# Decoder layer: gated recurrence, short convolution, cross-attention, mixture of experts

A Trainium2 kernel in raw Bass, and a series of changes to it. Each change is traced through the code, then its result is given.

The kernel runs one layer over 256 prompt tokens and 8 samples of 4 tokens, with one instruction stream per engine and explicit semaphores. The sync engine streams weight and cache tiles into the 8 slots of `ring`, and for the experts into 12 slots made of `ring`, `more_slots` and `kv_stage`; `tile_used` says when the tensor engine is done with a tile. The tensor engine works in units that alternate between two halves of PSUM: `unit_done` counts its finished events, which `EVENT` numbers, and `half_free` counts the release of a half, by two for each unit that used it. The vector engine routes the tokens, writes `loops` and `expert_of`, and announces them through `jobs_ready`. The expert phase is a loop of `n_loops` pairs of jobs and one last pair, followed by the final norm and the store of `y`.

## The inputs

The reference program's inputs, by name, type and shape:

~~~text
x_prompt: float32 [1, 256, 2048]
x_sample: float32 [8, 4, 2048]
state_rglru_h: float32 [1, 8, 1024]
state_rglru_conv: float32 [1, 8, 3, 1024]
state_sconv: float32 [1, 8, 2, 1024]
cache_mem_k: float32 [1, 8, 256, 4, 512]
cache_mem_v: float32 [1, 8, 256, 4, 512]
mem_prompt: float32 [1, 256, 2048]
norm_mix: float32 [1, 2048]
w_in: float32 [1, 2048, 5120]
rg_conv_w: float32 [1, 4, 1024]
rg_conv_b: float32 [1, 1024]
rg_w_a: float32 [1, 16, 64, 64]
rg_b_a: float32 [1, 1024]
rg_w_x: float32 [1, 16, 64, 64]
rg_b_x: float32 [1, 1024]
rg_lambda: float32 [1, 1024]
sc_conv_w: float32 [1, 3, 1024]
norm_rg_out: float32 [1, 1024]
norm_sc_out: float32 [1, 1024]
w_out: float32 [1, 2048, 2048]
norm_xattn: float32 [1, 2048]
norm_mem: float32 [1, 2048]
xa_w_q: float32 [1, 2048, 2048]
xa_w_k: float32 [1, 2048, 2048]
xa_w_v: float32 [1, 2048, 2048]
xa_w_o: float32 [1, 2048, 2048]
norm_moe: float32 [1, 2048]
router_group_w: float32 [1, 2048, 4]
router_group_b: float32 [1, 4]
router_expert_w: float32 [1, 2048, 16]
router_expert_b: float32 [1, 16]
expert_w_gate: float32 [1, 16, 2048, 512]
expert_w_up: float32 [1, 16, 2048, 512]
expert_w_down: float32 [1, 16, 512, 2048]
norm_final: float32 [2048]
~~~

## The kernel

This version passes the check below. Parts that the changes do not touch are left out, as marked.

~~~python
import math
from contextlib import ExitStack
import numpy as np
import concourse.bass as bass
from concourse import mybir
ALU = mybir.AluOpType
ACT = mybir.ActivationFunctionType
AX = mybir.AxisListType
F32 = mybir.dt.float32
I32 = mybir.dt.int32
P = 128
D = 2048
DB = D // P
TP = 256
NB, ST = 8, 4
T = TP + NB * ST
RG = D // 2
GB = RG // P
CW, SW = 4, 3
NM = 256
NH = 4
HB = DB // NH
NG, EG = 4, 4
NE = NG * EG
TOP_K = 2
FF = D // 4
EPS = 1e-6
RG_C = 8.0
SCALE = 1.0 / math.sqrt(D // NH)
XP = TP + NB * (CW - 1 + ST) + CW - 1
XO = XP - (CW - 1)
UP = TP + NB * (SW - 1 + ST) + SW - 1
UO = UP - (SW - 1)
SLOTS = 8
TW = 512
KT = 4
C = 64
NJ = 2 * -(-((TOP_K * T + NE * (C - 1)) // C) // 2)
NOWHERE = 1000
ROWS, _r = {}, 0
for _n, _c in (("norm_mix", 2), ("norm_xattn", 2), ("norm_mem", 2), ("norm_moe", 2), ("rg_conv_w", CW),
               ("rg_conv_b", 1), ("rg_b_a", 1), ("rg_b_x", 1), ("rg_lambda", 1), ("sc_conv_w", SW),
               ("norm_rg_out", 1), ("norm_sc_out", 1), ("state_rglru_conv", NB * (CW - 1)),
               ("state_rglru_h", NB), ("state_sconv", NB * (SW - 1)), ("norm_final", 2)):
    ROWS[_n] = _r
    _r += _c
NROWS = _r
S_CONV, S_H, S_SC = 0, (1 + NB) * (CW - 1), (1 + NB) * CW
NSTATE = S_SC + (1 + NB) * (SW - 1)
PE_EVENTS, MOE_SLOTS = 7, 12
NX = NJ - NE
TILE, _t = {}, 0
for _n, _c in (("w_in", 32), ("w_last", 8), ("w_k", 16), ("w_v", 16), ("w_out", 16), ("w_q", 16), ("keys_0", 2),
               ("attention", 4 * NB), ("prompt_v", 2), ("w_o", 16), ("moe", 24)):
    TILE[_n] = _t
    _t += _c
UNIT, _u = {}, 0
for _n, _c in (("x", 3), ("mem", 2), ("pack", 1), ("x_stat", 1), ("mem_stat", 1), ("w_in", 8), ("gates", 2),
               ("w_last", 2), ("gates_b", 2),
               ("w_k", 4), ("mix_stat", 1), ("w_v", 4), ("states", 1), ("w_out", 4), ("xattn_stat", 1), ("w_q", 4),
               ("keys_0", 2), ("sample", 5 * NB), ("prompt", 7), ("w_o", 4), ("moe_stat", 1), ("router", 1), ("logits", 1), ("h_tok", 3),
               ("places", 1), ("final_stat", 1), ("y", 3)):
    UNIT[_n] = _u
    _u += _c
EVENT, _e = {}, 0
for _n, _c in (("x", 3), ("mem", 2), ("pack", 1), ("x_stat", 2), ("mem_stat", 2), ("gates", 4), ("mix_stat", 2),
               ("states", 1), ("xattn_stat", 2), ("sample", 2 * NB), ("prompt", 6), ("moe_stat", 2), ("router", 1), ("logits", 1),
               ("h_tok", 3), ("places", 1), ("pick_0", 1), ("moe", 6), ("final_stat", 2), ("y", 3)):
    EVENT[_n] = _e
    _e += _c
class Count:
    def __init__(self, sem):
        self.sem, self.n, self.i, self.per = sem, 0, None, 0
    def tick(self, ins, by=1):
        ins.then_inc(self.sem, by)
        self.n += by
        return ins
    def value(self, n=None):
        n = self.n if n is None else n
        return n if self.i is None else n + self.i * self.per
    def enter(self, i, per):
        self.i, self.per, self.start = i, per, self.n
    def leave_dynamic(self, times):
        assert self.n - self.start == self.per, (self.n - self.start, self.per)
        self.n, self.i = self.start, times
    def leave(self, times):
        assert self.n - self.start == self.per, (self.n - self.start, self.per)
        self.n = self.start + times * self.per
        self.i = None
def build(nc, a, o):
    ctx = ExitStack()
    with ctx:
        def sb(name, shape, dt=F32):
            return ctx.enter_context(nc.sbuf_tensor(name, shape, dt))
        def sem(name):
            return ctx.enter_context(nc.semaphore(name))
        ring = sb("ring", [P, SLOTS, KT * TW])
        xT = sb("xT", [P, DB, T])
        hT = sb("hT", [P, DB, T])
        mT = sb("mT", [P, DB, NM])
        kv_stage = sb("kv_stage", [P, 2, 2, TW])
# ... lines 102 to 119 left out
        A = sb("A", [P, 17100])
        def cut(at, *shape):
            n = math.prod(shape)
            v = A[:, at:at + n]
            if len(shape) == 2:
                v = v.rearrange("p (a b) -> p a b", b=shape[1])
            if len(shape) == 3:
                v = v.rearrange("p (a b c) -> p a b c", b=shape[1], c=shape[2])
            return v, at + n
# ... lines 129 to 137 left out
        HG = GB // 2
# ... lines 139 to 172 left out
        A = A_all
        h_tok, at = cut(0, 2, D)
        h_sam, at = cut(at, TW)
        pick, at = cut(at, 3, 2 * C)
# ... lines 177 to 182 left out
        y_nat = ring[:, 0:3, :]
        moe_slots = [ring[:, (TILE["moe"] + n) % SLOTS, :] for n in range(SLOTS)] + [more_slots[:, n, :] for n in range(3)]
        moe_slots.append(kv_stage[:, :, :, :].rearrange("p a b c -> p (a b c)"))
        states_nat = kv_stage[:, :, :, :].rearrange("p a b c -> p (a b c)")[:, 0:RG]
        ps = ctx.enter_context(nc.psum_tensor("ps", [P, 8, 512], F32))
# ... lines 188 to 204 left out
        kv_stored = [sem("kv_stored0"), sem("kv_stored1")]
        states_ready, states_stored = sem("states_ready"), sem("states_stored")
        max_ready, probs_scaled = sem("max_ready"), sem("probs_scaled")
        gate_in, gate_exp, mask_ready, jobs_ready = map(sem, ("gate_in", "gate_exp", "mask_ready", "jobs_ready"))
        pick_ready, silu_ready = sem("pick_ready"), sem("silu_ready")
        y_stored = sem("y_stored")
        moe_loaded = [sem(f"moe_loaded{n}") for n in range(MOE_SLOTS)]
        h_rep_ready = sem("h_rep_ready")
        place_out, act_out, product_out, low_banks_out, high_banks_out = map(
            sem, ("place_out", "act_out", "product_out", "low_banks_out", "high_banks_out"))
        def G(n, w=4):
            return gt[:, :, 4 * n:4 * n + w]
        def gates_unit(h, n):
            return UNIT[("gates", "gates_b")[h]] + n
        def gain(name, b):
            return vec[:, b % GB, ROWS[name] + b // GB:ROWS[name] + b // GB + 1]
        def plus(n, i, per):
            return n if i is None else n + i * per
        def start_unit(pe, u, i=None, per=0):
            if u >= 2:
                pe.wait_ge(half_free[u % 2], plus(2 * (u // 2), i, per))
        def read_out(eng, u, i=None, per=0):
            eng.wait_ge(half_free[u % 2], plus(2 * (u // 2) + 2, i, per))
        def after_event(eng, e, i=None, per=0):
            eng.wait_ge(unit_done, plus(e + 1, i, per))
        def after_tile(eng, t, i=None, per=0):
            eng.wait_ge(tile_used, plus(t + 1, i, per))
        def bank(u, b):
            return ps[:, 4 * (u % 2) + b, :]
        def half(u, n=T, banks=4):
            return ps[:, 4 * (u % 2):4 * (u % 2) + banks, 0:n]
        def from_banks(u, n=P):
            return ps[:, 4 * (u % 2):4 * (u % 2) + 4, :].rearrange("p b (k n) -> p b k n", k=4)[:, :, :, 0:n]
        def quads(x):
            return x.rearrange("p (b k) n -> p b k n", k=4)
        def wait_tile(pe, t, i=None, per=8):
            pe.wait_ge(ring_loaded[t % SLOTS], plus(16 * (t // SLOTS + 1), i, 16 * per // SLOTS))
        def tile_of(t):
            return ring[:, t % SLOTS, :].rearrange("p (k n) -> p k n", k=KT)
        def moe_tile(m):
            return moe_slots[m % MOE_SLOTS]
        def wait_moe_tile(pe, m, i=None):
            pe.wait_ge(moe_loaded[m % MOE_SLOTS], plus(16 * (m // MOE_SLOTS + 1), i, 32))
        def sample_cols(x, lead, per):
            return x.rearrange("p (b t) -> p b t", t=lead + ST)[:, :, lead + ST - per:]
        def tiles_of(w):
            return w.rearrange("(g k p) m -> g p k m", k=KT, p=P)
        w_in, w_out, w_q, w_k, w_v, w_o = (tiles_of(a[n][0]) for n in (
            "w_in", "w_out", "xa_w_q", "xa_w_k", "xa_w_v", "xa_w_o"))
        e_gate = a["expert_w_gate"][0].rearrange("e (p g k) f -> e g p k f", k=KT, p=P)
        e_up = a["expert_w_up"][0].rearrange("e (p g k) f -> e g p k f", k=KT, p=P)
        e_down = a["expert_w_down"][0].rearrange("e (k p) m -> e p k m", p=P)
        cache = [a[n][0].rearrange("b (c p) h d -> b c p (h d)", p=P) for n in ("cache_mem_k", "cache_mem_v")]
        mem_out = [o[n][0].rearrange("b (c p) h d -> p (b c) (h d)", p=P) for n in ("p_mem_k", "p_mem_v")]
        block = ctx.enter_context(nc.Block())
        @block.sync
        def _(sp):
            sp.dma_start(x_nat[:, 0:2, :], a["x_prompt"][0].rearrange("(c p) d -> p c d", p=P)).then_inc(x_loaded, 16)
            sp.dma_start(x_nat[0:NB * ST, 2, :], a["x_sample"].rearrange("b t d -> (b t) d")).then_inc(x_loaded, 16)
            for name, rows in (("norm_mix", 2), ("norm_xattn", 2), ("norm_mem", 2), ("norm_moe", 2), ("rg_conv_w", CW),
                               ("rg_conv_b", 1), ("rg_b_a", 1), ("rg_b_x", 1), ("rg_lambda", 1), ("sc_conv_w", SW),
                               ("norm_rg_out", 1), ("norm_sc_out", 1), ("state_rglru_conv", NB * (CW - 1)),
                               ("state_rglru_h", NB), ("state_sconv", NB * (SW - 1)), ("norm_final", 2)):
                src = a[name]
                if name == "norm_final":
                    src = src.rearrange("(r c) -> r c", c=RG)
                elif name.startswith("norm") and rows == 2:
                    src = src[0].rearrange("(r c) -> r c", c=RG)
                elif name in ("state_rglru_conv", "state_sconv"):
                    src = src[0].rearrange("b r c -> (b r) c")
                elif len(src.shape) == 3:
                    src = src[0]
                sp.dma_start(pack[ROWS[name]:ROWS[name] + rows, :], src).then_inc(pack_loaded, 16)
            sp.dma_start(mem_nat[:, :, :], a["mem_prompt"][0].rearrange("(c p) d -> p c d", p=P)).then_inc(mem_loaded, 16)
            sp.wait_ge(wbd_zeroed, 1)
            for n, name in enumerate(("rg_w_a", "rg_w_x")):
                for e in range(2):
                    src = a[name][0].rearrange("(b two) i j -> two i b j", two=2)[e]
                    sp.dma_start(wbd[64 * e:64 * e + 64, n, :, 64 * e:64 * e + 64], src).then_inc(wbd_loaded, 16)
            sp.wait_ge(wr_zeroed, 1)
            sp.dma_start(wr[:, :, 0:NG], a["router_group_w"][0].rearrange("(b p) g -> p b g", p=P)).then_inc(wr_loaded, 16)
            sp.dma_start(wr[:, :, NG:NG + NE], a["router_expert_w"][0].rearrange("(b p) g -> p b g", p=P)).then_inc(wr_loaded, 16)
            sp.dma_start(rbias[:, 0:NG], a["router_group_b"][0].partition_broadcast(P)).then_inc(wr_loaded, 16)
            sp.dma_start(rbias[:, NG:], a["router_expert_b"][0].partition_broadcast(P)).then_inc(wr_loaded, 16)
            def load_tile(t, dst, src, i=None, per=8):
                if t >= SLOTS:
                    v = t - SLOTS + 1
                    sp.wait_ge(tile_used, v if i is None else v + i * per)
                sp.dma_start(dst, src).then_inc(ring_loaded[t % SLOTS], 16)
            def load_matrix(name, w, pairs):
                if name == "w_in":
                    for j in range(8):
                        load_tile(j, tile_of(j), w[j % 4, :, :, TW * (j // 4):TW * (j // 4) + TW])
                first = 1 if name == "w_in" else 0
                with sp.Fori(first, pairs) as i:
                    for j in range(8):
                        t = TILE[name] + j
                        v = t - SLOTS + 1
                        sp.wait_ge(tile_used, v + i * 8)
                        sp.dma_start(tile_of(t), w[j % 4, :, :, bass.ds(i * (2 * TW) + TW * (j // 4), TW)]
                                     ).then_inc(ring_loaded[t % SLOTS], 16)
            load_matrix("w_in", w_in, 5)
            load_matrix("w_k", w_k, 2)
            load_matrix("w_v", w_v, 2)
            load_matrix("w_out", w_out, 2)
            load_matrix("w_q", w_q, 2)
            def cache_tiles(t, n, j, i=None):
                for c in range(2):
                    src = cache[n][bass.ds(j, 1), c].rearrange("o p f -> (o p) f")
                    load_tile(t + c, ring[:, (t + c) % SLOTS, :], src, i)
            def prompt_tiles(t, n):
                for c in range(2):
                    load_tile(t + c, ring[:, (t + c) % SLOTS, :], mem_out[n][:, c, :])
            t = TILE["attention"]
            cache_tiles(TILE["keys_0"], 0, 0)
            with sp.Fori(0, NB // 2 - 1) as i:
                for s in range(2):
                    cache_tiles(t + 4 * s, 0, i * 2 + (s + 1), i)
                    cache_tiles(t + 4 * s + 2, 1, i * 2 + s, i)
            cache_tiles(t + 4 * NB - 8, 0, NB - 1)
            cache_tiles(t + 4 * NB - 6, 1, NB - 2)
            sp.wait_ge(kv_stored[0], 16 * 4)
            sp.wait_ge(kv_stored[1], 16 * 4)
            prompt_tiles(t + 4 * NB - 4, 0)
            cache_tiles(t + 4 * NB - 2, 1, NB - 1)
            prompt_tiles(TILE["prompt_v"], 1)
            load_matrix("w_o", w_o, 2)
            def moe_load(m, src, i=None, table=False):
                if m >= MOE_SLOTS:
                    if table:
                        sp.wait_ge(jobs_ready, 2)
                    sp.wait_ge(tile_used, plus(TILE["moe"] + m - MOE_SLOTS + 1, i, 24))
                elif m < SLOTS:
                    sp.wait_ge(tile_used, TILE["moe"] - SLOTS + m + 1)
                else:
                    sp.wait_ge(tile_used, TILE["w_o"])
                    if m == MOE_SLOTS - 1:
                        sp.wait_ge(states_stored, 16 * 6)
                sp.dma_start(moe_tile(m), src).then_inc(moe_loaded[m % MOE_SLOTS], 16)
            def branch_tiles(e, m, tiles, i=None):
                for j in tiles:
                    src = (e_gate, e_up)[j % 2][bass.ds(e, 1), j // 2].rearrange("o p k f -> (o p) (k f)")
                    moe_load(m + j, src, i)
            def down_tiles(experts, m, i=None):
                for j in range(8):
                    moe_load(m + j, e_down[bass.ds(experts[j % 2], 1), :, j // 2].rearrange("o p m -> (o p) m"), i,
                             table=(j < 2))
            branch_tiles(0, 0, range(8))
            branch_tiles(1, 8, range(4))
            sp.wait_ge(jobs_ready, 2)
            def expert(g):
                return sp.value_load(expert_of[0:1, bass.ds(g, 1)], min_val=0, max_val=NE - 1)
            n_loops = sp.value_load(loops[0:1, 0:1], min_val=NE // 2 - 1, max_val=NJ // 2 - 1)
            with sp.Fori(0, n_loops) as i:
                experts = [expert(i * 2 + n) for n in range(4)]
                branch_tiles(experts[1], 8, range(4, 8), i)
                down_tiles(experts, 16, i)
                branch_tiles(experts[2], 24, range(8), i)
                branch_tiles(experts[3], 32, range(4), i)
            experts = [expert(n_loops * 2 + n) for n in range(2)]
            branch_tiles(experts[1], 8, range(4, 8), n_loops)
            down_tiles(experts, 16, n_loops)
            for c in range(3):
                read_out(sp, UNIT["y"] + c)
                if c < 2:
                    sp.dma_start(o["y_prompt"][0, c * P:(c + 1) * P, :], y_nat[:, c, :]).then_inc(y_stored, 16)
                else:
                    sp.dma_start(o["y_sample"].rearrange("b t d -> (b t) d"), y_nat[0:NB * ST, 2, :]
                                 ).then_inc(y_stored, 16)
            sp.wait_ge(y_stored, 16 * 3)
        @block.gpsimd
        def _(pool):
            nc.gpsimd.memset(wbd[:, :, :, :].rearrange("p a b c -> p (a b c)"), 0.0).then_inc(wbd_zeroed, 1)
            nc.gpsimd.memset(wr[:, :, :], 0.0).then_inc(wr_zeroed, 1)
            nc.gpsimd.memset(ident[:, :], 0.0).then_inc(pool_step, 1)
            pool.wait_ge(pool_step, 1)
            nc.gpsimd.affine_select(out=ident[:, :], in_=ident[:, :], compare_op=ALU.not_equal, fill=1.0, base=0,
                                    pattern=[[-1, P]], channel_multiplier=1).then_inc(consts_set, 1)
            nc.gpsimd.memset(mean_d[:, :], 1.0 / (32 * D)).then_inc(consts_set, 1)
            nc.gpsimd.memset(mean_g[:, :], 1.0 / (32 * RG)).then_inc(consts_set, 1)
            nc.gpsimd.memset(ones[:, :], 1.0).then_inc(consts_set, 1)
            nc.gpsimd.memset(consts[:, 0:1], EPS).then_inc(consts_set, 1)
            nc.gpsimd.memset(consts[:, 1:2], -0.5).then_inc(consts_set, 1)
            pool.wait_ge(consts_set, 6)
            nc.gpsimd.affine_select(out=before[:, :], in_=ones[:, :], compare_op=ALU.is_gt, fill=0.0, base=0,
                                    pattern=[[1, P]], channel_multiplier=-1).then_inc(consts_set, 1)
            nc.gpsimd.iota(place_iota[:, :, :], pattern=[[0, 2], [1, C]], base=0, channel_multiplier=0,
                           allow_small_or_imprecise_dtypes=True).then_inc(consts_set, 1)
            nc.gpsimd.affine_select(out=seq_select[:, :], in_=ones[:, 0:NH * NB], compare_op=ALU.is_gt, fill=0.0, base=1,
                                    pattern=[[-ST, NH * NB]], channel_multiplier=1).then_inc(consts_set, 1)
            pool.wait_ge(consts_set, 9)
            nc.gpsimd.affine_select(out=seq_select[:, :], in_=seq_select[:, :], compare_op=ALU.is_gt, fill=0.0, base=ST,
                                    pattern=[[ST, NH * NB]], channel_multiplier=-1).then_inc(consts_set, 1)
            nc.gpsimd.tensor_copy(before_rep[0:NB * ST, :].rearrange("p (r t) -> p r t", r=4),
                                  before[0:NB * ST, 0:NB * ST].unsqueeze(1).broadcast_to([NB * ST, 4, NB * ST])
# ... lines 400 to 407 left out
            def out_rows(name, r0, n):
                dst = o[name][0]
                if len(dst.shape) == 3:
                    dst = dst.rearrange("b r c -> (b r) c")
                pool.dma_start(dst, s[r0:r0 + n, :]).then_inc(states_stored, 16)
            out_rows("p_conv", S_CONV, CW - 1)
            out_rows("s_conv", S_CONV + CW - 1, NB * (CW - 1))
# ... lines 415 to 417 left out
            out_rows("s_sc", S_SC + SW - 1, NB * (SW - 1))
            pool.wait_ge(states_stored, 16 * 6)
        @block.tensor
        def _(pe):
            mm = nc.tensor.matmul
            def turn(u, src_of, rows, blocks=DB):
                start_unit(pe, u)
                for b in range(blocks):
                    t = nc.tensor.transpose(bank(u, b // 4)[:, b % 4 * P:b % 4 * P + rows], src_of(b),
                                            ident[0:rows, 0:rows])
                t.then_inc(unit_done, 1)
# ... lines 429 to 438 left out
            def stat(name, parts, squares, partial, i=None, per=0, groups=True):
# ... lines 440 to 454 left out
                m.then_inc(unit_done, 1)
            stat("x_stat", [(mean_d, hT, range(DB), T)], squares_ready, (1, 1, 0), groups=False)
            stat("mem_stat", [(mean_d, mem_sq, range(DB), NM)], mem_sq_ready, (2, 2, 1), groups=False)
            def project(name, pairs, h=None):
                with pe.Fori(0, pairs) as i:
# ... lines 460 to 472 left out
            def gates(h):
                for n in range(2):
                    u = gates_unit(h, n)
                    start_unit(pe, u)
                    for b in range(HG):
                        m = mm(bank(u, b)[:, 0:XO], wbd[:, n, HG * h + b, :], xc[:, HG * h + b, :], start=True, stop=True)
                    m.then_inc(unit_done, 1)
# ... lines 480 to 500 left out
            stat("mix_stat", [(mean_g, sq_mix, range(GB), T), (mean_g, sq_mix, range(GB, DB), T)], squares_ready, (2, 3, 0),
                 groups=False)
            project_memory("w_v")
            u = UNIT["states"]
# ... lines 505 to 512 left out
            def keys(u, t, i=None):
                start_unit(pe, u, i, 10)
                wait_tile(pe, t, i)
                for b in range(DB):
                    m = nc.tensor.transpose(bank(u, b // 4)[:, b % 4 * P:(b % 4 + 1) * P],
                                            ring[:, t % SLOTS, b * P:(b + 1) * P], ident[:, :])
                m.then_inc(tile_used, 1)
# ... lines 520 to 606 left out
            for c in range(3):
                u = UNIT["h_tok"] + c
                start_unit(pe, u)
                if c == 2:
# ... lines 611 to 614 left out
                m.then_inc(unit_done, 1)
            u = UNIT["places"]
            start_unit(pe, u)
            pe.wait_ge(consts_set, 11)
# ... lines 619 to 629 left out
            def gather(blocks):
                for b in blocks:
                    for c in range(2):
                        mm(ps[:, b // 4, b % 4 * P:(b % 4 + 1) * P], h_tok[:, c, b * P:(b + 1) * P], pick[:, c, :],
                           start=(b % 4 == 0 and c == 0), stop=False, skip_group_check=True)
            def gather_samples():
                for j in range(4):
                    for r in range(4):
                        own = slice(32 * r, 32 * r + NB * ST)
                        m = mm(ps[:, r, j * P:(j + 1) * P], h_sam[own, j * P:(j + 1) * P], pick[own, 2, :],
                               start=False, stop=True, skip_group_check=True)
                m.then_inc(unit_done, 1)
            ACT_BANK, BRANCH_BANK, GATE_BANK, SPREAD_BANK = 4, 5, 6, 7
            def branch(s, t, i):
                for g in range(4):
                    wait_moe_tile(pe, t + 2 * g, i)
                    wait_moe_tile(pe, t + 2 * g + 1, i)
                    for k in range(KT):
                        b = KT * g + k
                        for n in range(2):
                            m = mm(ps[C * n:C * n + C, BRANCH_BANK, :], xe[:, b, C * s:C * s + C],
                                   moe_tile(t + 2 * g + n).rearrange("p (k n) -> p k n", k=KT)[:, k, :],
                                   start=(b == 0), stop=(b == DB - 1))
                    m.then_inc(tile_used, 2)
            def place():
                for c in range(3):
                    n = own_rows[c]
                    mm(ps[:, GATE_BANK, 0:2], pick[0:n, c, :], job_gate[0:n, c, :], start=(c == 0), stop=(c == 2))
                for c in range(3):
                    n = own_rows[c]
                    nc.tensor.transpose(ps[:, SPREAD_BANK, c * P:c * P + n], pick[0:n, c, :], ident[0:n, 0:n])
            def turn_act():
                for k in range(KT):
                    m = mm(ps[:, ACT_BANK, k * C:(k + 1) * C], act_nat[0:C, k * P:(k + 1) * P], ident[0:C, 0:C],
                           start=True, stop=True)
                m.then_inc(unit_done, 1)
            def scatter_bank(q):
                return 4 * ((q + 1) % 2)
# ... lines 668 to 707 left out
            for c in range(3):
                read_out(pe, UNIT["h_tok"] + c)
            read_out(pe, UNIT["places"])
            pe.wait_ge(jobs_ready, 2)
            n_loops = pe.value_load(loops[0:1, 0:1], min_val=NE // 2 - 1, max_val=NJ // 2 - 1)
            pe.wait_ge(pick_ready, 1)
            gather(range(DB))
            gather_samples()
            pe.wait_ge(low_banks_out, 2)
            branch(0, 0, None)
            with pe.Fori(0, n_loops) as i:
                pair(i, False)
            pair(n_loops, True)
            pe.wait_ge(low_banks_out, plus(4, n_loops, 4))
            pe.wait_ge(high_banks_out, plus(4, n_loops, 4))
            stat("final_stat", [(mean_d, hT, range(DB), T)], squares_ready, (10, 6, 0))
            for c in range(3):
                rows = P if c < 2 else NB * ST
# ... lines 726 to 734 left out
        def _(act):
# ... lines 736 to 751 left out
            fn(consts[:, 2:3], consts[:, 1:2], ACT.Exp).then_inc(lam_exp, 1)
            def root(name, dst, src, i=None):
                after_event(act, EVENT[name] + 1, i, PE_EVENTS)
                fn(dst, src, ACT.Sqrt, bias=consts[:, 0:1]).then_inc(half_free[UNIT[name] % 2], 2)
            root("x_stat", rstd[:, 0, :], bank(UNIT["x_stat"], 2)[:, 0:T])
            root("mem_stat", rstd[:, 1, 0:NM], bank(UNIT["mem_stat"], 2)[:, 0:NM])
            def to_padded(dst, u, g, lead):
                copy(dst[:, 4 * g:4 * g + 4, lead:lead + TP], half(u, TP)).then_inc(half_free[u % 2], 1)
                for b in range(4):
                    m = copy(sample_cols(dst[:, 4 * g + b, lead + TP:], lead, ST),
                             bank(u, b)[:, TP:T].rearrange("p (b t) -> p b t", t=ST))
                m.then_inc(half_free[u % 2], 1)
# ... lines 764 to 805 left out
            def squares(first, dst):
                for g in range(4):
                    read_out(act, first + g)
                    fn(dst[:, 4 * g:4 * g + 4, :], xT[:, 4 * g:4 * g + 4, :], ACT.Square).then_inc(squares_ready, 1)
# ... lines 810 to 815 left out
            def keys(u, c, t, i=None):
                after_tile(act, t, i, 8)
                copy(kT[:, 0:GB, c * P:(c + 1) * P].rearrange("p (b k) n -> p b k n", k=4), from_banks(u)[:, 0:2]
                     ).then_inc(half_free[u % 2], 1)
            def sequence_pair(u, t, j, i=None):
                for s in range(2):
                    act.wait_ge(max_ready, j + s + 1 if i is None else i * 2 + (s + 1))
                    fn(pr[:, 0, :], bank(u, 0)[:, 0:NM], ACT.Exp, bias=st[:, 1, 0:1], scale=SCALE,
                       accum_out=st[:, 2, 0:1]).then_inc(half_free[u % 2], 2)
                    keys(u + 1, 0, t, i)
                    keys(u + 3, 1, t + 1, i)
                    u, t = u + 5, t + 4
# ... lines 828 to 849 left out
            for c in range(3):
                u = UNIT["h_tok"] + c
                after_event(act, EVENT["h_tok"] + c)
                h = ps[:, 4 * (u % 2):4 * (u % 2) + 4, :].rearrange("p a b -> p (a b)").rearrange("p (q b) -> p b q", b=DB)
                if c < 2:
                    m = copy(h_tok[:, c, :].rearrange("p (b q) -> p b q", b=DB), h)
                else:
                    for r in range(4):
                        own = slice(32 * r, 32 * r + NB * ST)
                        m = copy(h_sam[own, :].rearrange("p (b q) -> p b q", b=4), h[own, 4 * r:4 * r + 4, :])
                m.then_inc(half_free[u % 2], 2)
            act.wait_ge(jobs_ready, 2)
            n_loops = act.value_load(loops[0:1, 0:1], min_val=NE // 2 - 1, max_val=NJ // 2 - 1)
            def lower(dst, first):
                return dst.rearrange("p (a b) -> p a b", a=4)[:, 0:2, :], ps[:, first:first + 2, :]
            def picked(e, i):
                after_event(act, e, i, PE_EVENTS)
                copy(*lower(xe[:, :, :].rearrange("p b c -> p (b c)"), 0)).then_inc(low_banks_out, 1)
            def gate_branch(t, i):
                after_tile(act, TILE["moe"] + t + 7, i, 24)
                fn(silu[0:C, :], ps[0:C, 5, :], ACT.Silu).then_inc(silu_ready, 1)
            def pair(i, last):
                e = EVENT["moe"]
                after_event(act, e, i, PE_EVENTS)
                for s in range(2):
                    copy(place_gate[C * s:C * s + C, 0:1], ps[C * s:C * s + C, 6, s:s + 1])
                copy(spread[:, :], ps[:, 7, 0:T]).then_inc(place_out, 1)
                gate_branch(8, i)
                after_tile(act, TILE["moe"] + 16 + 7, i, 24)
                act.wait_ge(place_out, plus(1, i, 1))
                dst, src = lower(y_pair, 4)
                fn(dst, src, ACT.Copy, scale=place_gate[:, 0:1]).then_inc(high_banks_out, 1)
                if not last:
                    picked(e + 2, i)
                    gate_branch(24, i)
            picked(EVENT["pick_0"], None)
            gate_branch(0, None)
            with act.Fori(0, n_loops) as i:
                pair(i, False)
            pair(n_loops, True)
            for g in range(4):
                act.wait_ge((high_banks_out, low_banks_out)[g % 2], plus(3 + g // 2, n_loops, 4))
                fn(hT[:, 4 * g:4 * g + 4, :], xT[:, 4 * g:4 * g + 4, :], ACT.Square).then_inc(squares_ready, 1)
            root("final_stat", rstd[:, 0, :], bank(UNIT["final_stat"], 2)[:, 0:T], n_loops)
            for c in range(3):
                rows = P if c < 2 else NB * ST
                u = UNIT["y"] + c
                after_event(act, EVENT["y"] + c, n_loops, PE_EVENTS)
                copy(y_nat[0:rows, c, 0:2 * TW].rearrange("p (a b) -> p a b", a=2), half(u, TW, 2)[0:rows]
                     ).then_inc(half_free[u % 2], 1)
        @block.vector
        def _(dve):
# ... lines 902 to 904 left out
            def then(ins):
                step.tick(ins)
                dve.wait_ge(dve_step, step.value())
# ... lines 908 to 917 left out
            def partial(name, count, banks, at=0, n=T, i=None):
                u = UNIT[name]
                after_event(dve, EVENT[name], i, PE_EVENTS)
                v.tensor_copy(rstd[:, at:at + banks, 0:n], half(u, n, banks)).then_inc(partial_ready, 1)
            def apply_norm(name, u, src, dst, blocks, rs, n, ready=None, i=None):
                read_out(dve, u)
                then(v.reciprocal(rs, rs))
                for b in blocks:
                    m = stt(out=dst[:, b, 0:n], in0=src[:, b, 0:n], scalar=gain(name, b % (2 * GB)), in1=rs,
                            op0=ALU.mult, op1=ALU.mult)
                    if ready is h_ready and b % 4 == 3:
                        m.then_inc(ready, 1)
                if ready is m_ready:
                    m.then_inc(ready, 1)
# ... lines 932 to 943 left out
            S = [small[:, n, :] for n in range(8)]
# ... lines 945 to 955 left out
            then(ts(S[6], S[5], -RG_C, None, ALU.mult))
            def conv(dst, src, n, w, taps, bias):
                for k in range(taps):
                    for b in range(GB):
                        wk = vec[:, b, ROWS[w] + k:ROWS[w] + k + 1]
                        if k:
                            m = stt(out=dst[:, b, :], in0=src[:, b, k:k + n], scalar=wk, in1=dst[:, b, :],
                                    op0=ALU.mult, op1=ALU.add)
                        elif bias:
                            m = ts(dst[:, b, :], src[:, b, 0:n], wk, vec[:, b, ROWS[bias]:ROWS[bias] + 1],
                                   ALU.mult, ALU.add)
                        else:
                            m = ts(dst[:, b, :], src[:, b, 0:n], wk, None, ALU.mult)
                    if k < taps - 1:
                        then(m)
# ... lines 971 to 1058 left out
            def add_residual(name):
                for g in range(4):
                    u = UNIT[name] + g
                    after_tile(dve, TILE[name] + 4 * g + 3)
                    x = xT[:, 4 * g:4 * g + 4, :]
                    tt(x, x, half(u), ALU.add).then_inc(half_free[u % 2], 2)
# ... lines 1065 to 1070 left out
            def keys(u, c, t, i=None):
                after_tile(dve, t, i, 8)
                v.tensor_copy(kT[:, GB:DB, c * P:(c + 1) * P].rearrange("p (b k) n -> p b k n", k=4),
                              from_banks(u)[:, 2:4]).then_inc(half_free[u % 2], 1)
            def sequence_pair(u, t, e, j, i=None):
                for s in range(2):
# ... lines 1077 to 1080 left out
                    then(v.reciprocal(st[:, 3, 0:1], st[:, 2, 0:1]))
                    of_seq = seq_mask[:, j + s:j + s + 1] if i is None else seq_mask[:, bass.ds(i * 2 + s, 1)]
                    then(tt(st[:, 3, 0:1], st[:, 3, 0:1], of_seq, ALU.mult))
                    ts(pr[:, 0, :], pr[:, 0, :], st[:, 3, 0:1], None, ALU.mult).then_inc(probs_scaled, 1)
# ... lines 1085 to 1132 left out
            def over(x, n):
                return x.broadcast_to([P, 3, n])
            def first_max(x, top, onehot, tmp):
                then(v.tensor_reduce(top, x, AX.X, ALU.max))
                then(tt(tmp, x, over(top, 4), ALU.is_equal))
                then(tt(tmp, tmp, w4.unsqueeze(1).broadcast_to([P, 3, 4]), ALU.mult))
                then(v.tensor_reduce(G(15, 1), tmp, AX.X, ALU.max))
                then(tt(onehot, tmp, over(G(15, 1), 4), ALU.is_equal))
# ... lines 1141 to 1187 left out
            then(m)
            u = UNIT["places"]
            after_event(dve, EVENT["places"])
            for c in range(3):
                m = stt(out=posm[:, c, :], in0=bank(u, c)[:, 0:NE], scalar=4.0 * NOWHERE, in1=mask16[:, c, :],
# ... lines 1193 to 1206 left out
            then(v.tensor_reduce(jt[:, 3, 0:1], jt[:, 4, 0:NX // 2], AX.X, ALU.add))
            ts(loops[0:1, 0:1], jt[0:1, 3, 0:1], float(NE // 2 - 1), None, ALU.add).then_inc(jobs_ready, 1)
            over_e = ends.unsqueeze(1).broadcast_to([P, NX, NE])
            then(tt(cmp[:, :, :], over_e, iota_g.unsqueeze(2).broadcast_to([P, NX, NE]), ALU.is_le))
# ... lines 1211 to 1217 left out
            v.tensor_copy(expert_of[0:1, 0:NE], place_iota[0:1, 0, 0:NE])
            v.tensor_copy(expert_of[0:1, NE:NJ], jt[0:1, 0, :]).then_inc(jobs_ready, 1)
            dve.wait_ge(jobs_ready, 2)
            n_loops = dve.value_load(loops[0:1, 0:1], min_val=NE // 2 - 1, max_val=NJ // 2 - 1)
            def make_picks(p):
                for s in range(2):
# ... lines 1224 to 1226 left out
                    else:
                        g = p * 2 + s
                        e = dve.value_load(expert_of[0:1, bass.ds(g, 1)], min_val=0, max_val=NE - 1)
                        first = job_first[:, bass.ds(g, 1)]
                        cols = lambda x: x[:, :, bass.ds(e, 1)]
                    v.tensor_copy(job_gate[:, :, s:s + 1], cols(gate16))
                    then(ts(shifted[:, s, 0:3], cols(posm).rearrange("p c o -> p (c o)"), first, None, ALU.subtract))
# ... lines 1234 to 1236 left out
            def upper(dst, first):
                return dst.rearrange("p (a b) -> p a b", a=4)[:, 2:4, :], ps[:, first + 2:first + 4, :]
            def picked(e, i):
                after_event(dve, e, i, PE_EVENTS)
                v.tensor_copy(*upper(xe[:, :, :].rearrange("p b c -> p (b c)"), 0)).then_inc(low_banks_out, 1)
            def turned_act(s, e, i):
                after_event(dve, e, i, PE_EVENTS)
                v.tensor_copy(actT[:, s, :, :].rearrange("p k c -> p (k c)"), ps[:, 4, 0:KT * C]).then_inc(act_out, 1)
            def product(t, n, i):
                after_tile(dve, TILE["moe"] + t + 7, i, 24)
                dve.wait_ge(silu_ready, plus(n, i, 2))
                tt(act_nat[0:C, :], silu[0:C, :], ps[C:2 * C, 5, :], ALU.mult).then_inc(product_out, 1)
            def pair(i, last):
                e = EVENT["moe"]
                turned_act(0, e, i)
                if not last:
                    make_picks(i + 1)
                product(8, 2, i)
                turned_act(1, e + 1, i)
                after_tile(dve, TILE["moe"] + 16 + 7, i, 24)
                dve.wait_ge(place_out, plus(1, i, 1))
                dst, src = upper(y_pair, 4)
                ts(dst, src, place_gate[:, 0:1], None, ALU.mult).then_inc(high_banks_out, 1)
                if not last:
                    picked(e + 2, i)
# ... lines 1262 to 1269 left out
            make_picks(0)
            picked(EVENT["pick_0"], None)
            product(0, 1, None)
            with dve.Fori(0, n_loops) as i:
                step.enter(i, 2)
                pair(i, False)
            step.leave_dynamic(n_loops)
            pair(n_loops, True)
            partial("final_stat", 6, 1, i=n_loops)
            apply_norm("norm_final", UNIT["final_stat"], xT, hT, range(DB), rstd[:, 0, :], T, h_ready, n_loops)
            for c in range(3):
                rows = P if c < 2 else NB * ST
                u = UNIT["y"] + c
                after_event(dve, EVENT["y"] + c, n_loops, PE_EVENTS)
                v.tensor_copy(y_nat[0:rows, c, 2 * TW:D].rearrange("p (a b) -> p a b", a=2),
                              ps[0:rows, 4 * (u % 2) + 2:4 * (u % 2) + 4, :]).then_inc(half_free[u % 2], 1)
    return nc
_INS = ['x_prompt', 'x_sample', 'state_rglru_h', 'state_rglru_conv', 'state_sconv', 'cache_mem_k', 'cache_mem_v',
# ... lines 1288 to 1291 left out
_OUTS = [('y_prompt', (1, TP, D)), ('y_sample', (NB, ST, D)), ('p_h', (1, 1, RG)), ('p_conv', (1, 1, CW - 1, RG)),
         ('p_sc', (1, 1, SW - 1, RG)), ('p_mem_k', (1, 1, NM, NH, D // NH)), ('p_mem_v', (1, 1, NM, NH, D // NH)),
         ('s_h', (1, NB, RG)), ('s_conv', (1, NB, CW - 1, RG)), ('s_sc', (1, NB, SW - 1, RG))]
def kernel(**inputs):
# ... lines 1296 to 1301 left out
    for name in _INS:
        x = _np.ascontiguousarray(inputs[name])
        arrays[f"in_{name}"] = x
        a[name] = nc.dram_tensor(f"in_{name}", x.shape, _mybir.dt.from_np(x.dtype), kind="ExternalInput").ap()
    for name, shape in _OUTS:
        o[name] = nc.dram_tensor(f"out_{name}", shape, _mybir.dt.float32, kind="ExternalOutput").ap()
# ... lines 1308 to 1311 left out
~~~

## The check

Each version is built for the chip and then run in the instruction-level simulator with its race detector on. The run must end, and the outputs must be finite and agree with the reference within bounds. A version can fail by a data race (a PSUM bank conflict among them), a semaphore race, a deadlock, NaN or inf, wrong values, a read of memory that it has not written, or a refusal by the build. The simulator fills memory that was never written with NaN and refuses most reads of bytes that still belong to an earlier tile.

## Change 1, to the kernel above

~~~diff
--- before.py
+++ after.py
@@ -329,10 +329,8 @@
             cache_tiles(t + 4 * NB - 2, 1, NB - 1)
             prompt_tiles(TILE["prompt_v"], 1)
             load_matrix("w_o", w_o, 2)
-            def moe_load(m, src, i=None, table=False):
+            def moe_load(m, src, i=None):
                 if m >= MOE_SLOTS:
-                    if table:
-                        sp.wait_ge(jobs_ready, 2)
                     sp.wait_ge(tile_used, plus(TILE["moe"] + m - MOE_SLOTS + 1, i, 24))
                 elif m < SLOTS:
                     sp.wait_ge(tile_used, TILE["moe"] - SLOTS + m + 1)
@@ -347,8 +345,7 @@
                     moe_load(m + j, src, i)
             def down_tiles(experts, m, i=None):
                 for j in range(8):
-                    moe_load(m + j, e_down[bass.ds(experts[j % 2], 1), :, j // 2].rearrange("o p m -> (o p) m"), i,
-                             table=(j < 2))
+                    moe_load(m + j, e_down[bass.ds(experts[j % 2], 1), :, j // 2].rearrange("o p m -> (o p) m"), i)
             branch_tiles(0, 0, range(8))
             branch_tiles(1, 8, range(4))
             sp.wait_ge(jobs_ready, 2)
@@ -363,7 +360,7 @@
                 branch_tiles(experts[3], 32, range(4), i)
             experts = [expert(n_loops * 2 + n) for n in range(2)]
             branch_tiles(experts[1], 8, range(4, 8), n_loops)
-            down_tiles(experts, 16, n_loops)
+            down_tiles([experts[0], expert(n_loops * 2 + 1)], 16, n_loops)
             for c in range(3):
                 read_out(sp, UNIT["y"] + c)
                 if c < 2:
~~~

The change drops the `table` argument of `moe_load` with its waits on `jobs_ready`, and the last `down_tiles` call now takes its second expert from a new `expert(n_loops * 2 + 1)` load. Two things are to be checked: whether every read of `expert_of` and `loops` on the sync engine still follows both `jobs_ready` increments, and whether the new load yields the expert that `experts[1]` names.

`jobs_ready` is incremented twice by the vector engine: on the `ts(loops[0:1, 0:1], ...)` line and on `v.tensor_copy(expert_of[0:1, NE:NJ], jt[0:1, 0, :])`. On the sync engine, `branch_tiles(0, 0, range(8))` and `branch_tiles(1, 8, range(4))` name experts 0 and 1 as constants and read neither table. Then comes `sp.wait_ge(jobs_ready, 2)`, and below it stand the load of `n_loops` and every call of `expert`. The dropped waits belonged to tiles 16 and 17 of `down_tiles`, issued after that line, with the same threshold 2. Each read still follows both increments, and those tiles keep their `tile_used` wait.

`experts[1]` comes from `expert(n_loops * 2 + n)` at `n = 1`, the index that the new call spells out. `NJ` is 24 and `n_loops` is 7 to 11, so the index is at most 23, inside the written entries. Between the two loads the sync engine issues tiles 12 to 15 into slots 0 to 3, which are views of `ring`. The new load reads the same finished entry, and the odd tiles 17 to 23 fetch the same expert.

Verdict: it passes the check.

Result: the version passed the check.

## Change 2, on top of change 1

~~~diff
--- before.py
+++ after.py
@@ -65,7 +65,7 @@
 EVENT, _e = {}, 0
 for _n, _c in (("x", 3), ("mem", 2), ("pack", 1), ("x_stat", 2), ("mem_stat", 2), ("gates", 4), ("mix_stat", 2),
                ("states", 1), ("xattn_stat", 2), ("sample", 2 * NB), ("prompt", 6), ("moe_stat", 2), ("router", 1), ("logits", 1),
-               ("h_tok", 3), ("places", 1), ("pick_0", 1), ("moe", 6), ("final_stat", 2), ("y", 3)):
+               ("h_tok", 3), ("places", 1), ("pick_0", 1), ("moe", 7), ("final_stat", 2), ("y", 3)):
     EVENT[_n] = _e
     _e += _c
 class Count:
@@ -360,7 +360,7 @@
                 branch_tiles(experts[3], 32, range(4), i)
             experts = [expert(n_loops * 2 + n) for n in range(2)]
             branch_tiles(experts[1], 8, range(4, 8), n_loops)
-            down_tiles([experts[0], expert(n_loops * 2 + 1)], 16, n_loops)
+            down_tiles(experts, 16, n_loops)
             for c in range(3):
                 read_out(sp, UNIT["y"] + c)
                 if c < 2:
~~~

The change raises the `moe` entry of `EVENT` from 6 to 7, and the last `down_tiles` call takes both experts from `experts` again. Two things are to be checked: whether `experts[1]` still holds its expert when the last `down_tiles` uses it, and whether `unit_done` reaches each threshold that `after_event` derives from `EVENT["final_stat"]` and `EVENT["y"]`.

`experts[1]` is loaded by `expert(n_loops * 2 + n)` at `n = 1` just after the loop. `branch_tiles(experts[1], 8, range(4, 8), n_loops)` uses it, and the next statement is `down_tiles(experts, 16, n_loops)`. No expert is loaded between them, so the value is intact.

Summed over the table, `EVENT["moe"]` is 50. `EVENT["final_stat"]` was 56 in the version it starts from and is now 57. The diff leaves the tensor engine's increments of `unit_done` alone: `PE_EVENTS` = 7 per trip and six in the last pair. The first of the two `final_stat` increments therefore brings the count to 57 + 7 * `n_loops`.

On the vector engine `partial("final_stat", 6, 1, i=n_loops)` now waits for 58 + 7 * `n_loops`, which is the second increment. That one is the closing `m.then_inc(unit_done, 1)` of `stat`, whose `(10, 6, 0)` requires the sixth `partial_ready`. This very `partial` is what supplies the sixth. The tensor engine waits for the copy, and the copy waits for the tensor engine's next matmul. `root`, one event later, and the sync engine's `read_out` of `y` are parked behind them.

Verdict: it deadlocks.

Result: the version deadlocked.

~~~text
DeadlockException: Deadlock detected!
simulate(): machine quiescent with 11 timeline(s) still parked — deadlock:
  Core 0: PE waits for DVE, DVE waits for PE.
  The program has branches, so an instruction said to be still to come may never run.
  Core 0: PE is stuck at I-3319 (Matmult, kernel.py:451): partial_ready (Sem120) is 5 and must be >= 6. DVE I-4640 (TensorCopy, kernel.py:918) would add 1, but DVE is stuck at it.
  Core 0: DVE is stuck at I-4640 (TensorCopy, kernel.py:918): unit_done (Sem109) is 106 and must be >= 107. PE I-3319 (Matmult, kernel.py:451) would add 1, but PE is stuck at it; 3 more instructions would add to it.
[cut]
~~~

## Change 3, on top of change 1

~~~diff
--- before.py
+++ after.py
@@ -253,7 +253,7 @@
             "w_in", "w_out", "xa_w_q", "xa_w_k", "xa_w_v", "xa_w_o"))
         e_gate = a["expert_w_gate"][0].rearrange("e (p g k) f -> e g p k f", k=KT, p=P)
         e_up = a["expert_w_up"][0].rearrange("e (p g k) f -> e g p k f", k=KT, p=P)
-        e_down = a["expert_w_down"][0].rearrange("e (k p) m -> e p k m", p=P)
+        e_down = a["expert_w_down"][0].rearrange("e (k p) m -> e k p m", p=P)
         cache = [a[n][0].rearrange("b (c p) h d -> b c p (h d)", p=P) for n in ("cache_mem_k", "cache_mem_v")]
         mem_out = [o[n][0].rearrange("b (c p) h d -> p (b c) (h d)", p=P) for n in ("p_mem_k", "p_mem_v")]
         block = ctx.enter_context(nc.Block())
@@ -336,8 +336,6 @@
                     sp.wait_ge(tile_used, TILE["moe"] - SLOTS + m + 1)
                 else:
                     sp.wait_ge(tile_used, TILE["w_o"])
-                    if m == MOE_SLOTS - 1:
-                        sp.wait_ge(states_stored, 16 * 6)
                 sp.dma_start(moe_tile(m), src).then_inc(moe_loaded[m % MOE_SLOTS], 16)
             def branch_tiles(e, m, tiles, i=None):
                 for j in tiles:
@@ -345,7 +343,7 @@
                     moe_load(m + j, src, i)
             def down_tiles(experts, m, i=None):
                 for j in range(8):
-                    moe_load(m + j, e_down[bass.ds(experts[j % 2], 1), :, j // 2].rearrange("o p m -> (o p) m"), i)
+                    moe_load(m + j, e_down[bass.ds(experts[j % 2], 1), j // 2].rearrange("o p m -> (o p) m"), i)
             branch_tiles(0, 0, range(8))
             branch_tiles(1, 8, range(4))
             sp.wait_ge(jobs_ready, 2)
@@ -360,7 +358,7 @@
                 branch_tiles(experts[3], 32, range(4), i)
             experts = [expert(n_loops * 2 + n) for n in range(2)]
             branch_tiles(experts[1], 8, range(4, 8), n_loops)
-            down_tiles([experts[0], expert(n_loops * 2 + 1)], 16, n_loops)
+            down_tiles(experts, 16, n_loops)
             for c in range(3):
                 read_out(sp, UNIT["y"] + c)
                 if c < 2:
~~~

The change reorders the axes of `e_down` and its index in `down_tiles`, removes the `states_stored` wait from `moe_load`, and uses `experts` in the last `down_tiles`. Two things are to be checked: whether the stores out of `states_nat` have finished before `moe_load` writes the slot in `kv_stage`, and whether `e_down` still gives each tile the same rows in the same order.

`moe_slots` holds eight views of `ring`, three of `more_slots`, and at index 11 all of `kv_stage`; `states_nat` is the first `RG` = 1024 columns of the same `kv_stage`. Pool's `out_rows` stores the state rows out of it with six DMAs, each adding 16 to `states_stored`, beginning with the three rows of `"p_conv"`. On the sync engine `branch_tiles(1, 8, range(4))` reaches `m` = 11 and writes 128 partitions of 2048 columns there. Its own wait is now for `tile_used` to reach `TILE["w_o"]` = 140; tile 7 before it has waited for 156.

That semaphore counts tiles the tensor engine has consumed and says nothing about Pool's DMAs. The earlier `kv_stored` waits cover the memory stores, and Pool's own wait for 16 * 6 holds Pool alone. The Trainium skill's DMA page gives completion semaphores as the ordering between DMAs, so the tile load can overwrite state rows that the `"p_conv"` store is still reading.

`e_down` now has `k` before `p`, and `j // 2` moved with it: each tile is still rows `k * 128 + p`. The last `down_tiles` reads the same `experts[1]`. The unordered write to `kv_stage` remains.

Verdict: it fails with a data race.

Result: the version failed with a data race.

~~~text
RaceCondition: Single-core race (core 0)
WRITE(kv_stage) without proper synchronization with prior op READ(kv_stage) that updates states_stored to 16, but this WRITE only waited on states_stored >= 0. Both are SDMA packets (numbered per (queue, engine) ring, over the whole run, in the order their producers registered them): prior is packets on SWDGE queue 0 (qPoolDynamic) engines 0,1,2 (#8 on engine 0); current is packets on HWDGE queue of SP (qSPDynamicHW) engines 0,1,2,3,4,5,6,7,8,9,10,11,12,13,14,15 (#194 on engine 0): different DMA queues, and nothing but a waited semaphore orders packets across queues. Remedy: wait the earlier D [cut]
[cut]
~~~
